# A change to a kernel

A Trainium2 kernel in raw Bass for eight cores. Each change is traced through the code before it is run; then its result is given, and at the end why.

## The inputs

From the reference program:

~~~python
D_MODEL = 1024
BATCH = 4
SEQ = 4096
DEPTH = 1
D_MIX = 2 * D_MODEL
D_POOL = D_MIX // 2
D_MLSTM = D_MIX - D_POOL
POOL_WINDOWS = (2, 4, 8, 16)
N_POOL_GROUPS = len(POOL_WINDOWS)
POOL_GROUP_DIM = D_POOL // N_POOL_GROUPS
N_HEADS = 4
HEAD_DIM = D_MLSTM // N_HEADS
QKV_BLOCK = 4
N_QKV_BLOCKS = D_MLSTM // QKV_BLOCK
CONV_WIDTH = 5
CHUNK = 128
N_DIRS = 2
EPS = 1e-6
NEG_INF = -1e30
def setup_inputs(seed: int = 0) -> dict:
    key = jax.random.key(seed)
    ks = jax.random.split(key, 20)
    nrm = jax.random.normal
    f32 = jnp.float32
    x = nrm(ks[0], (BATCH, SEQ, D_MODEL), f32)
    norm_in_g = 1.0 + 0.1 * nrm(ks[1], (DEPTH, D_MODEL), f32)
    w_in = nrm(ks[2], (DEPTH, D_MODEL, 2 * D_MIX), f32) * D_MODEL ** -0.5
    pool_w = nrm(ks[3], (DEPTH, N_POOL_GROUPS, POOL_GROUP_DIM, POOL_GROUP_DIM), f32) * POOL_GROUP_DIM ** -0.5
    pool_scale = 1.0 + 0.1 * nrm(ks[4], (DEPTH, D_POOL), f32)
    conv_w = nrm(ks[5], (DEPTH, CONV_WIDTH, D_MLSTM), f32) * CONV_WIDTH ** -0.5
    conv_b = 0.01 * nrm(ks[6], (DEPTH, D_MLSTM), f32)
    w_q = nrm(ks[7], (DEPTH, N_QKV_BLOCKS, QKV_BLOCK, QKV_BLOCK), f32) * QKV_BLOCK ** -0.5
    w_k = nrm(ks[8], (DEPTH, N_QKV_BLOCKS, QKV_BLOCK, QKV_BLOCK), f32) * QKV_BLOCK ** -0.5
    w_v = nrm(ks[9], (DEPTH, N_QKV_BLOCKS, QKV_BLOCK, QKV_BLOCK), f32) * QKV_BLOCK ** -0.5
    w_gates = nrm(ks[10], (DEPTH, N_DIRS, 3 * D_MLSTM, 2 * N_HEADS), f32) * (3 * D_MLSTM) ** -0.5
    b_i = 0.1 * nrm(ks[11], (DEPTH, N_DIRS, N_HEADS), f32)
    b_f = jnp.linspace(3.0, 6.0, N_HEADS, dtype=f32) + 0.1 * nrm(ks[12], (DEPTH, N_DIRS, N_HEADS), f32)
    b_gates = jnp.concatenate([b_i, b_f], axis=-1)
    mh_norm_w = 1.0 + 0.1 * nrm(ks[13], (DEPTH, D_MLSTM), f32)
    skip_w = 1.0 + 0.1 * nrm(ks[14], (DEPTH, D_MLSTM), f32)
    w_out = nrm(ks[15], (DEPTH, D_MIX, D_MODEL), f32) * D_MIX ** -0.5
    norm_out_g = 1.0 + 0.1 * nrm(ks[16], (D_MODEL,), f32)
    return {"x": x, "norm_in_g": norm_in_g, "w_in": w_in, "pool_w": pool_w, "pool_scale": pool_scale,
            "conv_w": conv_w, "conv_b": conv_b, "w_q": w_q, "w_k": w_k, "w_v": w_v,
            "w_gates": w_gates, "b_gates": b_gates, "mh_norm_w": mh_norm_w, "skip_w": skip_w,
            "w_out": w_out, "norm_out_g": norm_out_g}
~~~

## The kernel

This version passes the check below. Parts that the changes do not touch are left out, as marked.

~~~python
import numpy as np
import concourse.bass as bass
import concourse.mybir as mybir
from concourse.bass_utils import run_bass_kernel_spmd
F32 = mybir.dt.float32
BF16 = mybir.dt.bfloat16
AF = mybir.ActivationFunctionType
ALU = mybir.AluOpType
D = 1024
SEQ = 4096
NOWN = 2048
EPS = 1e-6
POOL_WINDOWS = (2, 4, 8, 16)
BAND_AT = [0, 130, 262, 398]
BAND_END_AT = [542, 671, 801, 933]
N_BAND = 1072
N_TPE = 9
def merged(*lists):
    placed = []
    for n, elements in enumerate(lists):
        total = sum(w for w, _ in elements) or 1.0
        at = 0.0
        for j, (w, steps) in enumerate(elements):
            placed.append((at / total, n, j, steps))
            at += w
    placed.sort(key=lambda p: p[:3])
    return [s for p in placed for s in p[3]]
def x_list(tiles):
    out = []
    for x in tiles:
        turn = [("xT", x), ("uTd" if x % 2 else "uTa", x)] if x < N_TPE else [("xtr", x)]
        out.append((1.0, ([("xstat", 5)] if x == 5 else []) + [("xn", x)] + ([("xstat", x + 2)] if x < 3 else []) + ([("xdma", x + 3)] if 5 <= x + 3 < 32 else [])))
        ahead = [("xstat", x + 1)] if 5 <= x < 31 else []
        out.append((1.0, turn + ahead + ([("utst", x // 4)] if x % 4 == 3 and x >= 15 else [])))
    return out
def pace(name, i):
    if name == "px":
        return ("mx", 1 + i // 4, 1 + 2 * (i % 4))
    if name == "pz":
        return ("mx", 3 + i // 4, 1 + 2 * (i % 4))
    if name == "mz":
        return ("conv", 7, i)
    if i < 4:
        return ("mx", 7, 2 * i)
    return ("U", 0, 28 + (i - 4) // 4, i % 4)
WO_ROWS = (12, 13, 14, 15, 9, 10, 11, 0, 1, 2, 3)
def paced(steps, names):
    behind = {}
    for name, n in names:
        for i in range(n):
            behind.setdefault(pace(name, i), []).append(("wld", name, i))
    return [s for st in steps for s in [st] + behind.get(st, [])]
# ... lines 53 to 71 left out
def kv_list(T):
    turn = [(0.5, [("cT", T), ("cTa" if T % 2 else "cTd", T)])]
    return turn + [(0.5, [("vt", T, 0)]), (0.5, [("vt", T, 1), ("va1", T)] + ([("vrst", T)] if T >= 16 else []))]
def scan_list(d, T, kv=()):
    upd = T != (31 if d == 0 else 16)
    out = [(0.6, [("S", 0, T), ("srst", T)])] + list(kv) if d == 0 else []
    def u(h):
        return [("U", d, T, h), ("X", d, T, h)] if upd else []
    def cb(h):
        return [("cb", d, T, h)] if upd else []
    def ev(j):
        return [("hf", T, j)] if d == 0 else [("ho", T, 2 * j), ("ho", T, 2 * j + 1)]
# ... lines 84 to 95 left out
        for T in range(4 * b, 4 * b + 4):
# ... lines 97 to 103 left out
    for T in range(4 * b, 4 * b + 4):
        out += scan_list(0, T, kv_list(T + 1) if T % 4 != 3 else ())
    return out
def px_elements(T):
    return [(1.75, [("px", T, 0)]), (1.75, [("px", T, 1)])]
def bulk_list(p):
    first, second = px_elements(2 * p + 1), px_elements(2 * p) if p >= 8 else []
    if p == 15:
        return first + second + [(1.75, [("mz", p, j)] + ([("wld", "wo2")] if j == 3 else [])) for j in range(4)]
    out = first + [(1.75, [("pz", p + 1, 0)]), (1.75, [("pz", p + 1, 1)])]
    out += [(0.35, [("band", p + 1, 0)]), (1.75, [("pz", p + 1, 2)]), (0.35, [("band", p + 1, 1)]), (1.75, [("pz", p + 1, 3)])]
    if p == 7:
        return out + [(0.35, [("band", 8, 2)]), (0.35, [("band", 8, 3)])]
    out += [(0.0, [("ldu", p - 1)]), (0.35, [("band", p + 1, 2)]), second[0], (0.35, [("band", p + 1, 3)]), second[1]]
    return out + [(1.75, [("mz", p, j)]) for j in range(4)]
LENGTH = {"mx": 1.73, "conv": 1.08, "q": 0.25, "gate": 1.6, "gc": 0.7, "vt": 0.22, "cT": 0.45, "S": 0.45, "B": 0.67, "U": 0.25,
# ... lines 120 to 142 left out
    def spread(start, length, elements):
        total, at, out = sum(w for w, _ in elements), 0.0, []
        for w, steps in elements:
            out.append((start + length * at / total, steps))
            at += w
        return out
# ... lines 149 to 154 left out
        for T in range(4 * b, 4 * b + 4):
# ... lines 156 to 164 left out
    def ready(st):
        if st[0] == "U":
            return max(pd, state.get(("vt", st[2]), 0.0))
        if st[0] == "B":
            return max(bb, state.get((0, st[2] - 1, 2 * st[3] + 1), 0.0), state.get(("vt", st[2]), 0.0), state.get(("S", st[2]), 0.0))
        if st[0] == "gc":
            return state.get(("gate", st[1]), 0.0)
        if st[0] == "vt":
            return state.get(("gc", st[1] // 4), 0.0)
        return 0.0
    def first(steps):
        return next((st for st in steps if st[0] in LENGTH), None)
    def allowed(steps):
        return all(n in placed for st in steps for n in needs(st))
# ... lines 179 to 181 left out
        queue = (scan, fill, gates, tiles)[n]
        if n in (0, 2) and first(queue[0][1]) and ready(first(queue[0][1])) > now:
            n = next((m for at, m in heads if m == 1 and at < heads[0][0] + 0.12 or m == 0 and n == 2 and not ready(first(scan[0][1]) or ("none",)) > now), n)
        steps = (scan, fill, gates, tiles)[n].pop(0)[1]
# ... lines 186 to 202 left out
def fa_list(T):
    return [(2.5, [("bn", T)]), (2.0, [("rs", T)]), (0.5, [("nm", T)]), (2.5, [("hn", T)]), (2.8, [("sct", T)]),
            (1.5, [("hT", T), ("ymt", T)]), (5.0, [("ym", T)])]
def fb_list(T):
    return [(3.5, [("wo", T, 0), ("oo", T, 0)]), (4.5, [("wo", T, 1), ("oo", T, 1)]), (1.5, [("osq", T)]), (1.0, [("os", T)]),
            (1.0, [("outt", T), ("outst", T)])]
def last_tiles(bulk):
    pieces = [s for _, e in bulk for s in e]
    assert sorted(pieces) == sorted([("px", 15, i) for i in range(2)] + [(n, 8, j) for n in ("pz", "band") for j in range(4)]), pieces
    placed = [(0.0, [("ldx", 17), ("ldh", 16), ("ldct", 16)])]
    for T, at in ((17, (0.1, 1.2, 2.8, 4.6, 5.8, 7.2, 8.4)), (16, (9.2, 10.0, 10.3, 11.8, 12.6, 13.0, 14.0))):
        placed += [(t, e) for t, (_, e) in zip(at, scan_list(1, T))]
    for T, at in ((18, (0.0, 0.2, 2.6, 2.7, 3.0, 6.3, 8.6)), (17, (9.0, 10.9, 13.4, 13.5, 14.0, 16.0, 18.2)),
                  (16, (14.6, 16.8, 18.4, 18.5, 19.0, 21.5, 24.5))):
        placed += [(t, e) for t, (_, e) in zip(at, fa_list(T))]
    for T, at in ((19, (2.0, 7.0, 10.5, 12.2, 14.0)), (18, (19.5, 23.0, 27.0, 27.2, 29.0)), (17, (26.8, 30.4, 34.2, 34.4, 36.5))):
        placed += [(t, e) for t, (_, e) in zip(at, fb_list(T))]
    placed += [(14.1, [("ldx", 16)])]
    placed += [(t, [("px", 15, i)]) for i, t in enumerate((0.3, 5.0))]
    placed += [(t, [("pz", 8, j)]) for j, t in enumerate((10.3, 12.0, 14.2, 16.5))]
    placed += [(t, [("band", 8, j)]) for j, t in enumerate((13.6, 16.0, 18.3, 18.8))]
    placed += [(34.0, [("wo", 16, 0), ("oo", 16, 0)]), (37.0, [("osqh", 0), ("osh",)]), (37.5, [("wo", 16, 1), ("oo", 16, 1), ("osqh", 1), ("os", 16)])]
    placed += [(40.0, [("outth", 0), ("outsth", 0), ("outth", 1), ("outsth", 1)])]
    return [s for _, e in sorted(placed, key=lambda p: p[0]) for s in e]
def fold_lists(b):
    if b == 0:
        return [(1.0, [])] + [(0.3, [("bdt", i)]) for i in range(24, 32)]
    if b == 1:
        return [(1.5, [("aq", h), ("aqev", h)]) for h in range(2)] + [(0.5, [("ldpw",)])]
    if b == 2:
        return [(1.0, [("pws", g)]) for g in range(4)]
    if b == 3:
        return [(1.0, [("pfold", i)]) for i in range(16)]
    return []
def order():
    folds = [[("bdt", 8 * n + cc) for n in range(3)] for cc in range(8)]
    steps = [("xdma", x) for x in range(5)] + [("gdiag",), ("cd", 0), ("cd", 1), ("xstat", 0), ("grow", 0), ("grow", 1)]
    steps += [s for f in folds[:5] for s in f] + [("xstat", 1), ("fold", 0), ("fold", 1)]
    for x in range(5):
        steps += [s for _, e in x_list([x]) for s in e]
        steps += {0: [("wld", "mx", 1)], 2: [("wld", "mx", 2), ("wld", "mx", 3)]}.get(x, [])
        if x == 0:
            steps += [s for f in folds[5:] for s in f]
        if x < 3:
            steps += [("fold", 2 * x + 2), ("fold", 2 * x + 3)]
    steps += [("foldev",)]
    for b in range(5):
        tiles = x_list([x for x in range(4 * b + 5, 4 * b + 9) if x < 32])
        tiles = [(6.0, [])] + tiles + [(0.5, [])] if b == 0 else tiles + [(1.5, [])]
        steps += merged(a_list(b), b_list(b - 1) if b > 0 else [], tiles, fold_lists(b))
    bulk = []
    for p in range(13, 6, -1):
        bulk += bulk_list(p)
    steps += scan_blocks()
    share = sum(w for w, _ in bulk) / 14
    steps = paced(steps, (("px", 8), ("pz", 8), ("mz", 8), ("out", len(WO_ROWS))))
    steps += [("ldx", 30), ("ldx", 29)]
    for T in range(31, 16, -1):
        steps += [("ldc", T - 1), ("ldqv", T - 1)]
        if T == 17:
            return steps + last_tiles(bulk)
        if T == 30:
            steps += [("ldx", 31)]
        if 16 <= T <= 28:
            steps += [("ldx", T)]
        if T == 30:
            steps += [("ldh", 29)]
        if 17 <= T <= 29:
            steps += [("ldh", T - 1)]
        if T >= 17:
            steps += [("ldct", T - 1)]
        part, w = [], 0.0
        if T >= 30:
            part = bulk_list(14)[8:14] if T == 31 else bulk_list(14)[14:]
        while T < 30 and bulk and (w + bulk[0][0] / 2 <= share * 1.001 or T == 16):
            part.append(bulk.pop(0))
            w += part[-1][0]
        steps += merged(scan_list(1, T) + ([(6.0, [])] if T <= 17 else []), fa_list(T + 1) if T < 31 else [], fb_list(T + 2) if 16 < T < 30 else [], part)
def mm_drain(st):
    kind = st[0]
    return {"grow": ("act", "grow"), "cT": ("act", "cTa") if kind == "cT" and st[1] % 2 else ("dve", "cTd"), "xT": ("dve", "uTd") if kind == "xT" and st[1] % 2 else ("act", "uTa"), "mx": ("act", "mx"),
            "conv": ("act", "conv"), "q": ("dve", "q"), "gate": ("dve", "gb1"), "gc": ("act", "gx"), "vt": ("act", "vt"), "S": ("dve", "SR"), "px": ("act", "px"),
            "pz": ("act", "pz"), "mz": ("act", "mz"), "band": ("dve", "band"), "hT": ("dve", "ymt"), "wo": ("dve", "oo"),
            "aq": ("dve", "aqev"), "pfold": ("act", "pfold")}.get(kind)
class Plan:
    def __init__(self, steps):
        self.steps = steps
        self.nth, self.total = {}, {}
        self.use, self.freed = {}, {"mm": [], "pd": [], "bb": []}
        for st in steps:
            self.total[st[0]] = self.total.get(st[0], 0) + 1
            assert st not in self.nth, st
            self.nth[st] = self.total[st[0]]
            if st[0] == "S":
                self.nth[("SR",) + st[1:]] = self.nth[st]
            kind = st[0]
            if kind == "fold" and st[1] == 0:
                self.take("pd", ("fold",), "dve", ("foldev",))
            elif mm_drain(st):
                engine, drain = mm_drain(st)
                self.take("mm", st, engine, (drain,) + st[1:])
            elif kind == "UU":
                self.take("pd" if st[2] % 2 == 0 else "bb", st, "dve", ("X1",) + st[1:])
            elif kind == "U":
                self.take("pd", st, "dve", ("X",) + st[1:])
            elif kind == "B" and st[1] == 0:
                self.take("bb", st, "dve", ("hf",) + st[2:])
            elif kind == "B":
                self.take("bb", st, "dve", ("ho", st[2], 2 * st[3] + 1))
    def take(self, ring, st, engine, drain):
        self.use[st] = len(self.freed[ring])
        self.freed[ring].append((engine, drain))
class Lane:
    def __init__(self, name, eng, sems, plan):
        self.name, self.eng, self.sems, self.plan = name, eng, sems, plan
        self.seen = {}
    def wait_ge(self, sem, n):
        if n > self.seen.get(sem, 0):
            self.eng.wait_ge(self.sems[sem], n)
            self.seen[sem] = n
    def after(self, engine, *step):
        self.wait_ge(engine + "_" + step[0], self.plan.nth[step])
class Sems(dict):
    def __init__(self, nc):
        super().__init__()
        self.nc = nc
    def __missing__(self, name):
        self[name] = self.nc.alloc_semaphore(name="s_" + name)
        return self[name]
class K:
    pass
def bank_free(pe, ring, depth, st):
    u = pe.plan.use[st]
    if u >= depth:
        engine, drain = pe.plan.freed[ring][u - depth]
        pe.after(engine, *drain)
def mm(lane, k, *st):
    return k.MM[lane.plan.use[st] % 4]
def build_program():
    nc = bass.Bass("TRN2", target_bir_lowering=False)
    k = K()
    def din(name, shape, dt=F32):
        return nc.dram_tensor(name, shape, dt, kind="ExternalInput").ap()
# ... lines 346 to 358 left out
    k.out = nc.dram_tensor("out", [NOWN, D], F32, kind="ExternalOutput").ap()
    def dscr(name, shape, dt):
        return nc.dram_tensor(name, shape, dt, kind="Internal").ap()
# ... lines 362 to 369 left out
    def area(size):
        o = at[0]
        at[0] += (size + 31) // 32 * 32
        return o
    def sb(name, shape, dt, offset):
        return nc.alloc_sbuf_tensor_at("sb_" + name, shape, dt, offset=offset)
    def fresh(name, shape, dt):
        n = 1
        for s in shape[1:]:
            n *= s
        return sb(name, shape, dt, area(n * (4 if dt == F32 else 2)))
# ... lines 381 to 407 left out
    k.CS = [fresh(f"cs{h}", [128, 2, 257], F32) for h in range(4)]
    k.ST = [fresh(f"st{i}", [128, 4, 128], BF16) for i in range(2)]
    k.SR = fresh("sr", [128, 4, 128], BF16)
    k.JUNK = fresh("junk", [128, D], BF16)
    o_cb, o_hf = area(4 * 2 * 1056), area(12352)
    k.CB = [[sb(f"cb{i}_{h}", [128, 2, 257], BF16, o_cb + (i * 4 + h) * 1056) for h in range(4)] for i in range(2)]
    k.HF = [sb(f"hf{i}", [128, D], F32, o_hf + i * 4096) for i in range(2)]
    k.VAR = [sb(f"var{i}", [128, 4, 257], BF16, o_hf + 8192 + i * 2080) for i in range(2)]
    k.HF3 = [k.HF[1], k.HF[0], sb("hf3_2", [128, D], F32, o_hf + 8192)]
    k.BDT = sb("bdt", [128, 24, 128], F32, o_cb)
# ... lines 418 to 433 left out
    k.HN = sb("hn", [128, D], BF16, o + 14336)
    k.CT3 = [sb("ct3_0", [128, D], BF16, o + 16384)]
    o = area(33280)
    k.UT = [sb(f"ut{i}", [128, 8, 528], BF16, o + i * 8448) for i in range(2)]
# ... lines 438 to 450 left out
    k.SMZ = [sb(f"smz{i}", [128, 8, 256], BF16, o + i * 4096) for i in range(2)]
    k.CT3.append(sb("ct3_1", [128, D], BF16, o_gin + 2048))
    k.C3 = [sb(f"c3_{i}", [128, 8, 128], BF16, o + 8192 + i * 2048) for i in range(3)]
    o = area(16384)
    k.QTB = [sb(f"qtb{i}", [128, 4, 8, 128], BF16, o + i * 8192) for i in range(2)]
    k.Q3 = [sb(f"q3_{i}", [128, 8, 128], BF16, o + 8192 + i * 2048) for i in range(2)]
    k.YM = [sb(f"ym{i}", [128, 8, 128], BF16, o + 12288 + i * 2048) for i in range(2)]
    k.WPXT = sb("w_pxt", [128, 8, D], BF16, o)
    o_yp = o
    o = area(8192)
    k.XT += [sb(f"xt{i}", [128, D], F32, o + (i - 3) * 4096) for i in (3, 4)]
    k.CT = [sb(f"ct{i}", [128, D], BF16, o + i * 2048) for i in range(4)]
    k.OO = [sb(f"oo{i}", [128, D], F32, o + i * 4096) for i in range(2)] + [sb("oo2", [128, D], F32, o_oo2)]
    o = area(8320)
    k.VAF = [sb(f"vaf{i}", [128, 4, 257], BF16, o + i * 2080) for i in range(4)]
    k.VA3 = [sb(f"va3_{i}", [128, 4, 257], BF16, o + 4096 + i * 2080) for i in range(2)]
    k.YPT = [sb(f"ypt{i}", [128, 8, 256], BF16, o_yp + i * 4096) for i in range(2)] + [sb("ypt2", [128, 8, 256], BF16, o)]
    k.MM = [nc.alloc_psum_tensor(f"ps_mm{i}", [128, 512], F32) for i in range(4)]
    k.BB = nc.alloc_psum_tensor("ps_bb", [128, 2, 512], F32)
    k.PD = nc.alloc_psum_tensor("ps_pd", [128, 2, 512], F32)
# ... lines 471 to 474 left out
    sp_program(Lane("sp", nc.sync, sems, plan), k)
# ... lines 476 to 482 left out
def nth_of(T, ring):
    return len([t for t in range(16, T + 1) if t % ring == T % ring])
def sp_program(sp, k):
# ... lines 486 to 488 left out
    for kind, *a in sp.plan.steps:
# ... lines 490 to 524 left out
        elif kind == "qst":
            b = a[0]
            sp.after("dve", "q", b, 7)
            e.dma_start(out=k.Q_s[b - 4, :, :].rearrange("p (t c q) -> p t c q", c=8, q=128),
                        in_=k.QTB[b % 2][:, :, :, :]).then_inc(s[f"qst{b % 2}"], 16)
        elif kind == "srst":
            T = a[0]
            sp.after("dve", "SR", 0, T)
            e.dma_start(out=k.SR_s[T - 16, :, :].rearrange("p (h t) -> p h t", t=128), in_=k.SR[:, :, :]).then_inc(s["srst"], 16)
        elif kind == "vrst":
            T = a[0]
            sp.wait_ge("pool_vr", T - 15)
            e.dma_start(out=k.VAR_s[T - 16, :, :].rearrange("p (h e) -> p h e", e=257),
                        in_=k.VAR[T % 2][:, :, :]).then_inc(s[f"vrst{T % 2}"], 16)
        elif kind == "hfst":
            T = a[0]
# ... lines 541 to 547 left out
        elif kind == "ldu":
            p = a[0]
            if p >= 13:
                sp.after("pe", "conv", 6, 7)
                sp.after("pe", "gate", 6)
                sp.after("pe", "vt", 27, 1)
                sp.after("pool", "halo", 7)
            if p <= 12:
                sp.after("pe", "pz", p + 2, 3)
                sp.after("pe", "mz", p + 2, 3)
            if p == 7:
                sp.wait_ge("utst1", 16)
                e.dma_start(out=k.UTP[1][:, :, 128:256], in_=k.UT15_s[:, :, :]).then_inc(s["ldu1"], 16)
            else:
                b = p // 2
                sp.wait_ge(f"utst{b % 2}", {4: 32, 5: 48, 6: 64, 7: 80}[b])
                e.dma_start(out=k.UTP[p % 2][:, :, :], in_=k.UT_s[b - 4, :, p % 2, :, :]).then_inc(s[f"ldu{p % 2}"], 16)
        elif kind == "ldc":
            T = a[0]
            b, i = T // 4, T % 4
            if T >= 28:
                sp.after("pe", "S", 0, 31)
                sp.after("pe", "gate", 7)
                sp.wait_ge("cst1", 32)
            if T <= 28:
                sp.after("pool", "ym", T + 3)
            sp.wait_ge(f"cst{b % 2}", 16 * ((b - 4) // 2 + 1))
            e.dma_start(out=k.C3[T % 3][:, :, :], in_=k.C_s[b - 4, :, i * 1024:(i + 1) * 1024].rearrange("p (c q) -> p c q", q=128)).then_inc(s[f"ldc{T % 3}"], 16)
        elif kind == "ldqv":
            T = a[0]
            b, i = T // 4, T % 4
            sp.after("pe", "B", 0, 31, 1)
            sp.wait_ge("qst1", 32)
            if T <= 29:
                sp.after("pe", "B", 1, T + 2, 1)
            sp.wait_ge(f"qst{b % 2}", 16 * ((b - 4) // 2 + 1))
            e.dma_start(out=k.Q3[T % 2][:, :, :], in_=k.Q_s[b - 4, :, i * 1024:(i + 1) * 1024].rearrange("p (c q) -> p c q", q=128)).then_inc(s[f"ldqv{T % 2}"], 16)
            sp.after("pe", "U", 0, 30, 3)
            if T <= 29:
                sp.after("pe", "U", 1, T + 2, 3)
            sp.wait_ge(f"vrst{T % 2}", 16 * nth_of(T, 2))
            e.dma_start(out=k.VA3[T % 2][:, :, :], in_=k.VAR_s[T - 16, :, :].rearrange("p (h e) -> p h e", e=257)).then_inc(s[f"ldqv{T % 2}"], 16)
            sp.wait_ge("srst", 16 * (T - 15))
            e.dma_start(out=k.ST[T % 2][:, :, :], in_=k.SR_s[T - 16, :, :].rearrange("p (h t) -> p h t", t=128)).then_inc(s[f"ldqv{T % 2}"], 16)
        elif kind == "ldct":
            T = a[0]
            sp.after("pe", "vt", 31, 1)
            sp.after("dve", "xn", 31)
            if T <= 29:
                sp.after("pe", "U", 1, T + 2, 3)
            sp.wait_ge(f"ldc{T % 3}", 16 * (ldx_nth(T) - (1 if T % 3 == 1 else 0)))
            e.dma_start_transpose(out=k.CT3[T % 2][:].rearrange("p (c q) -> p c q", q=128),
                                  in_=k.C3[T % 3][:, :, :].rearrange("p c q -> p (c q)")).then_inc(s[f"ldqv{T % 2}"], 16)
        elif kind == "ldh":
            T = a[0]
            if T == 29:
                sp.wait_ge("vrst0", 128)
                sp.wait_ge("vrst1", 128)
                sp.after("pe", "B", 1, 31, 1)
                sp.after("pe", "U", 1, 31, 3)
            else:
                sp.after("act", "hn", T + 3)
                sp.after("dve", "bn", T + 3)
            sp.wait_ge(f"hfst{T % 2}", 16 * nth_of(T, 2))
            e.dma_start(out=k.HF3[(31 - T) % 3][:], in_=k.HF_s[T - 16, :, :]).then_inc(s[f"ldh{(31 - T) % 3}"], 16)
        elif kind == "ldx":
            T = a[0]
            if T == 31:
                sp.after("pe", "U", 1, 31, 3)
            elif T == 30:
                sp.after("pe", "U", 0, 30, 3)
            elif T == 29:
                sp.after("pe", "vt", 31, 1)
                sp.after("pe", "gate", 7)
                sp.after("pe", "conv", 7, 7)
            else:
                sp.wait_ge(f"outst{T % 3}", 16 * ldx_nth(T + 3))
            e.dma_start(out=k.OO[T % 3][:], in_=k.xl[T * 128:(T + 1) * 128, :]).then_inc(s[f"ldx{T % 3}"], 16)
        elif kind == "outsth":
            half = a[0]
            cols = slice(half * 512, (half + 1) * 512)
            sp.after("dve", "outth", half)
            e.dma_start(out=k.out[0:128, cols], in_=k.OO[1][:, cols]).then_inc(s["outst1"], 16)
        elif kind == "outst":
            T = a[0]
            sp.after("dve", "outt", T)
            e.dma_start(out=k.out[(T - 16) * 128:(T - 15) * 128, :], in_=k.OO[T % 3][:]).then_inc(s[f"outst{T % 3}"], 16)
def ct_free(lane, T):
    if T < 4:
        lane.after("dve", "xn", 4)
    elif T < 20:
        lane.after("pe", "UU", T // 4 - 1 if T < 16 else 3, 3)
    else:
        lane.after("pe", "U", 0, T - 4, 3)
def c_of(lane, k, T):
    if T == 31:
        lane.after("act", "conv", 7, 7)
        return k.CTB[1][:, 3, :, :]
    lane.wait_ge(f"ldc{T % 3}", 16 * (ldx_nth(T) - (1 if T % 3 == 1 else 0)))
    return k.C3[T % 3]
def qv_of(lane, k, T):
    if T == 31:
        lane.after("dve", "q", 7, 7)
        lane.wait_ge("pool_vr", 16)
        lane.after("dve", "SR", 0, 31)
        lane.after("act", "cTa", 31)
        return k.QTB[1][:, 3, :, :], k.VAR[1], k.CT[3], k.SR
    lane.wait_ge(f"ldqv{T % 2}", 64 * ((31 - T) // 2 + (1 - T % 2)))
    return k.Q3[T % 2], k.VA3[T % 2], k.CT3[T % 2], k.ST[T % 2]
def ldx_nth(T):
    return len([t for t in range(T, 32) if t % 3 == T % 3])
def xt_of(x):
    return x if x in (3, 4) else x % 3
def xt_nth(x):
    return len([t for t in range(x + 1) if xt_of(t) == xt_of(x)])
def wait_turned(lane, x):
    if x < N_TPE:
        lane.after(*(("dve", "uTd", x) if x % 2 else ("act", "uTa", x)))
    else:
        lane.wait_ge(f"tr{x % 2}", 16 * sum(2 if t % 4 == 0 else 1 for t in range(N_TPE + (x - N_TPE) % 2, x + 1, 2)))
def wait_u(lane, x):
    wait_turned(lane, x)
    if x >= 1:
        wait_turned(lane, x - 1)
def pool_program(pool, k):
    s, e = pool.sems, pool.eng
    w_in_v = k.w_in.rearrange("(kc p) c -> p kc c", p=128)
    w_out_v = k.w_out.rearrange("(k p) d -> p k d", p=128)
    load_w_mx(pool, k, w_in_v, 0)
    e.memset(k.ONE[:], 1.0).then_inc(s["pool_one"], 1)
    e.memset(k.MH[:], -0.5).then_inc(s["pool_mh"], 1)
    e.memset(k.SUF[:, 3, :], 0.0).then_inc(s["pool_suf3"], 1)
    pool.wait_ge("pool_mh", 1)
    for kind, *a in pool.plan.steps:
        if kind == "xstat":
            x = a[0]
            c = (x % 4) * 4
            pool.after("act", "xstat", x)
            if x >= 4:
                pool.after("dve", "xn", x - 4)
            e.tensor_scalar_add(out=k.SSR[:, c + 1:c + 2], in0=k.SSR[:, c:c + 1], scalar1=EPS).then_inc(s["pool_xms"], 1)
            pool.wait_ge("pool_xms", x + 1)
            e.tensor_tensor(out=k.SSR[:, c + 2:c + 3], in0=k.SSR[:, c + 1:c + 2], in1=k.MH[:, 0:1],
                            op=ALU.pow).then_inc(s["pool_xstat"], 1)
        elif kind == "cd":
            j = a[0]
            pool.wait_ge("dve_idb", 1)
            pool.wait_ge("c_sm", 16)
            e.tensor_tensor(out=k.CD[:, j * 5:(j + 1) * 5, :], in0=k.IDB[:, :].unsqueeze(1).broadcast_to([128, 5, 128]),
                            in1=k.CW[:, j * 5:(j + 1) * 5].unsqueeze(2).broadcast_to([128, 5, 128]), op=ALU.mult).then_inc(s["pool_cd"], 1)
        elif kind == "edge":
            if a[0] == 0:
                e.memset(k.MXT[0][:, :, 0:2], 0.0).then_inc(s["pool_edge"], 1)
            else:
                pool.after("pe", "conv", 5, 7)
                pool.after("pe", "gate", 5)
                pool.after("pe", "vt", 23, 1)
                e.memset(k.MXT[1][:, :, 514:516], 0.0).then_inc(s["pool_edge"], 1)
        elif kind == "halo":
            b = a[0]
            pool.after("act", "mx", b - 1, 7)
# ... lines 709 to 724 left out
        elif kind == "va1":
            T = a[0]
# ... lines 727 to 733 left out
                                op=ALU.mult).then_inc(s["pool_va"], 1)
            else:
                ga = k.GA[:, T - 16, :].unsqueeze(2)
                e.tensor_copy(out=k.VAF[i][:, :, 256:257], in_=ga[:, 0:4, :])
                e.tensor_tensor(out=k.VAF[i][:, :, 0:256], in0=k.VAR[T % 2][:, :, 0:256], in1=ga[:, 0:4, :].broadcast_to([128, 4, 256]),
                                op=ALU.mult).then_inc(s["pool_va"], 1)
                e.tensor_copy(out=k.VAR[T % 2][:, :, 256:257], in_=ga[:, 4:8, :])
                pool.wait_ge("pool_va", T + 1)
                e.tensor_tensor(out=k.VAR[T % 2][:, :, 0:256], in0=k.VAR[T % 2][:, :, 0:256], in1=ga[:, 4:8, :].broadcast_to([128, 4, 256]),
                                op=ALU.mult).then_inc(s["pool_vr"], 1)
        elif kind == "wld":
            if a[0] == "mx":
                pool.wait_ge("xt2" if a[1] == 1 else "xt4", 16)
                load_w_mx(pool, k, w_in_v, a[1])
            elif a[0] == "wo2":
                pool.wait_ge("utst1", 80)
                pool.after("pe", "pz", 15, 3)
                pool.after("pe", "mz", 15, 3)
                e.dma_start(out=k.WO[:, 4:9, :], in_=w_out_v[:, 4:9, :], max_dma_last_dim=4096).then_inc(s["c_wo"], 16)
            else:
                name, i = a
                pool.after("pe", *pace(name, i))
                if name == "px":
                    e.dma_start(out=k.WPXT[:, i, :], in_=k.w_pxT[i * 128:(i + 1) * 128, :], max_dma_last_dim=4096).then_inc(s["c_wpxt"], 16)
                elif name == "pz":
                    if i == 0:
                        e.dma_start(out=k.BND[:], in_=k.bands[:, :], max_dma_last_dim=4096).then_inc(s["c_bnd"], 16)
                    e.dma_start(out=k.WPZ[:, i, :], in_=w_in_v[:, i, D:2 * D], max_dma_last_dim=4096).then_inc(s["c_wpz"], 16)
                elif name == "mz":
                    pool.after("pe", "mx", 7, 7)
                    e.dma_start(out=k.WMZ[:, i, :], in_=w_in_v[:, i, 3 * D:4 * D], max_dma_last_dim=4096).then_inc(s["c_wmz"], 16)
                else:
                    row = WO_ROWS[i]
                    wait_u(pool, 31)
                    pool.after("dve", "xn", 31)
                    if row < 4:
                        pool.wait_ge("utst0", 64)
                    e.dma_start(out=k.WO[:, row, :], in_=w_out_v[:, row, :], max_dma_last_dim=4096).then_inc(s["c_wo"], 16)
        elif kind == "rs":
            T = a[0]
            pool.after("dve", "bn", T)
            if T < 31:
                pool.after("act", "hn", T + 1)
            n = 31 - T
            e.tensor_scalar_add(out=k.RS[:, 0:4], in0=k.MV[:, :, 1], scalar1=EPS).then_inc(s["pool_rs1"], 1)
            pool.wait_ge("pool_rs1", n + 1)
            e.tensor_tensor(out=k.RS[:, 4:8], in0=k.RS[:, 0:4], in1=k.MH[:, 0:4], op=ALU.pow).then_inc(s["pool_rs"], 1)
        elif kind == "sct":
            T = a[0]
            c = c_of(pool, k, T)
            if T == 31:
                pool.wait_ge("cst1", 32)
            else:
                pool.wait_ge(f"ldqv{T % 2}", 64 * ((31 - T) // 2 + (1 - T % 2)))
            e.tensor_tensor(out=c[:, :, :], in0=c[:, :, :], in1=k.SKIP.unsqueeze(2).broadcast_to([128, 8, 128]),
                            op=ALU.mult).then_inc(s["pool_sct"], 1)
        elif kind == "ym":
            T = a[0]
            p, t = T // 2, (T % 2) * 128
            pool.after("pool", "sct", T)
            pool.after("dve", "ymt", T)
            e.tensor_tensor(out=k.TT[:, :, :], in0=k.TT[:, :, :], in1=c_of(pool, k, T)[:, :, :], op=ALU.add).then_inc(s["pool_tadd"], 1)
            pool.wait_ge("pool_tadd", 32 - T)
            pool.after("act", "mz", p, 3)
            if T <= 29:
                pool.after("pe", "wo", T + 2, 1)
            else:
                pool.after("pe", "B", 0, 31, 1)
                pool.wait_ge("qst1", 32)
            e.tensor_tensor(out=k.YM[T % 2][:, :, :], in0=k.TT[:, :, :], in1=k.SMZ[p % 2][:, :, t:t + 128], op=ALU.mult).then_inc(s["pool_ym"], 1)
        elif kind == "osh":
            pool.after("act", "osqh", 0)
            e.tensor_scalar(out=k.SS[:, 6:7], in0=k.SS[:, 4:5], scalar1=1.0 / D, scalar2=EPS,
                            op0=ALU.mult, op1=ALU.add).then_inc(s["pool_osh"], 1)
        elif kind == "os" and a[0] == 16:
            pool.after("act", "osqh", 1)
            pool.after("dve", "outt", 17)
            e.tensor_scalar(out=k.SS[:, 7:8], in0=k.SS[:, 5:6], scalar1=1.0 / D, scalar2=None, op0=ALU.mult).then_inc(s["pool_os1"], 1)
            pool.after("pool", "osh")
            pool.wait_ge("pool_os1", 16)
            e.tensor_tensor(out=k.SS[:, 1:2], in0=k.SS[:, 6:7], in1=k.SS[:, 7:8], op=ALU.add).then_inc(s["pool_os1"], 1)
            pool.wait_ge("pool_os1", 17)
            e.tensor_tensor(out=k.SS[:, 2:3], in0=k.SS[:, 1:2], in1=k.MH[:, 0:1], op=ALU.pow).then_inc(s["pool_os"], 1)
        elif kind == "os":
            T = a[0]
            n = 31 - T
            pool.after("act", "osq", T)
            if T < 31:
                pool.after("dve", "outt", T + 1)
            e.tensor_scalar(out=k.SS[:, 1:2], in0=k.SS[:, 0:1], scalar1=1.0 / D, scalar2=EPS,
                            op0=ALU.mult, op1=ALU.add).then_inc(s["pool_os1"], 1)
            pool.wait_ge("pool_os1", n + 1)
            e.tensor_tensor(out=k.SS[:, 2:3], in0=k.SS[:, 1:2], in1=k.MH[:, 0:1], op=ALU.pow).then_inc(s["pool_os"], 1)
def load_w_mx(pool, k, w_in_v, j):
    pool.eng.dma_start(out=k.WMX[:, :, j * 256:(j + 1) * 256], in_=w_in_v[:, :, 2 * D + j * 256:2 * D + (j + 1) * 256],
                       max_dma_last_dim=4096).then_inc(pool.sems[f"c_wmx{j}"], 16)
def vaf_free(lane, T):
    if 4 <= T < 20:
        lane.after("pe", "UU", T // 4 - 1 if T < 16 else 3, 3)
    elif T >= 20:
        lane.after("pe", "B", 0, T - 4, 1)
        lane.after("pe", "U", 0, T - 4, 3)
def var_free(lane, T):
    if T >= 18:
        lane.wait_ge(f"vrst{T % 2}", 16 * nth_of(T - 2, 2))
    else:
        lane.after("pe", "gc", 3)
        lane.after("pe", "pfold", 15)
def act_program(act, k):
    s, e = act.sems, act.eng
    for kind, *a in act.plan.steps:
# ... lines 845 to 863 left out
        elif kind == "cTa":
            T = a[0]
            act.after("pe", "cT", T)
            ct_free(act, T)
            e.activation(out=k.CT[T % 4][:], in_=mm(act, k, "cT", T).bitcast(BF16)[:, :], func=AF.Copy).then_inc(s["act_cTa"], 1)
        elif kind == "grow":
            half = a[0]
# ... lines 871 to 906 left out
        elif kind == "gx":
            b = a[0]
            GP = mm(act, k, "gc", b)
# ... lines 910 to 941 left out
        elif kind == "vt":
# ... lines 943 to 946 left out
            else:
                var_free(act, T)
            dst = k.VAF[T % 4] if T < 16 else k.VAR[T % 2]
            e.activation(out=dst[:, 2 * half:2 * half + 2, 0:256], in_=mm(act, k, kind, *a)[:].rearrange("p (h e) -> p h e", e=256),
                         func=AF.Copy).then_inc(s["act_vt"], 1)
# ... lines 952 to 984 left out
        elif kind == "hn":
            T = a[0]
# ... lines 987 to 1001 left out
        elif kind == "osq":
            T = a[0]
# ... lines 1004 to 1008 left out
def wait_ut_free(lane, x):
    b = x // 4
    if b == 2:
        lane.after("pe", "mxh", 7)
    elif b > 2:
        lane.after("pe", "mx", b - 2, 7)
    if b >= 5:
        lane.wait_ge(f"utst{b % 2}", {5: 16, 6: 32, 7: 48}[b])
def dve_program(dve, k):
    s, e = dve.sems, dve.eng
    for kind, *a in dve.plan.steps:
# ... lines 1020 to 1038 left out
        elif kind == "cTd":
            T = a[0]
            dve.after("pe", "cT", T)
            ct_free(dve, T)
            e.tensor_copy(out=k.CT[T % 4][:], in_=mm(dve, k, "cT", T).bitcast(BF16)[:, :]).then_inc(s["dve_cTd"], 1)
        elif kind == "gdiag":
            dve.wait_ge("c_idf", 16)
# ... lines 1046 to 1069 left out
        elif kind == "q":
# ... lines 1071 to 1076 left out
            else:
                dve.after("pe", "pfold", 15)
            e.tensor_copy(out=k.QTB[b % 2][:, :, cc, :], in_=mm(dve, k, kind, *a)[:].rearrange("p (t q) -> p t q", q=128)).then_inc(s["dve_q"], 1)
        elif kind == "gb1":
            b = a[0]
# ... lines 1082 to 1086 left out
        elif kind == "gz":
            b = a[0]
            GP = mm(dve, k, "gc", b)
# ... lines 1090 to 1122 left out
        elif kind == "S":
# ... lines 1124 to 1128 left out
            scores = mm(dve, k, "S", d, T)[:].rearrange("p (h t) -> p h t", t=128)
            e.tensor_tensor(out=k.ST[T % 2][:, :, :], in0=scores, in1=k.LF.unsqueeze(1).broadcast_to([128, 4, 128]),
                            op=ALU.mult).then_inc(s["dve_S"], 1)
            dve.wait_ge("srst", 16 * (T - 16))
            e.tensor_tensor(out=k.SR[:, :, :], in0=scores, in1=k.LR.unsqueeze(1).broadcast_to([128, 4, 128]),
                            op=ALU.mult).then_inc(s["dve_SR"], 1)
        elif kind == "dn":
# ... lines 1136 to 1164 left out
        elif kind == "ho":
            T, h = a
            HF = k.HF3[(31 - T) % 3]
# ... lines 1168 to 1174 left out
        elif kind == "bn":
            T = a[0]
            HF = k.HF3[(31 - T) % 3]
# ... lines 1178 to 1187 left out
        elif kind == "nm":
            T = a[0]
# ... lines 1190 to 1192 left out
        elif kind == "ymt":
            T = a[0]
# ... lines 1195 to 1216 left out
        elif kind == "oo":
            T, half = a
            cols = slice(half * 512, (half + 1) * 512)
            dve.after("pe", "wo", T, half)
            dve.wait_ge(f"ldx{T % 3}", 16 * ldx_nth(T))
            e.tensor_tensor(out=k.OO[T % 3][:, cols], in0=mm(dve, k, "wo", T, half)[:], in1=k.OO[T % 3][:, cols], op=ALU.add).then_inc(s["dve_oo"], 1)
        elif kind == "outth":
# ... lines 1224 to 1230 left out
        elif kind == "outt":
            T = a[0]
# ... lines 1233 to 1238 left out
def ypt_of(p):
    return (15 - p) % 3
def u_of(lane, k, p):
    if p == 15:
        wait_u(lane, 31)
        return k.UT[1][:, :, 256:512]
    lane.wait_ge(f"ldu{p % 2}", 16 * ((15 - p) // 2 + (1 if p % 2 == 0 else 0)))
    return k.UTP[p % 2]
def pe_program(pe, k):
    s, e = pe.sems, pe.eng
    for st in pe.plan.steps:
# ... lines 1250 to 1260 left out
        elif kind == "cT":
            T = a[0]
# ... lines 1263 to 1337 left out
                e.matmul(ps[:, 32:64], lhsT=k.ONES, rhs=k.SPL[:, :, :], start=True, stop=True).then_inc(s["pe_gc"], 1)
        elif kind == "vt":
            T, half = a
            b, i = T // 4, T % 4
            pe.after("act", "mx", b, 7)
            if b == 0:
                pe.after("act", "mxh", 7)
            else:
                pe.after("pool", "halo", b)
            pe.after("dve", "bdt", 31)
            ps = mm(pe, k, *st)
            for c4 in range(4):
                cc = half * 4 + c4
                op = e.matmul(ps[:, c4 * 128:(c4 + 1) * 128], lhsT=k.MXT[b % 2][:, cc, 2 + i * 128:130 + i * 128], rhs=k.BDV[:, cc, :],
                              start=True, stop=True)
            op.then_inc(s["pe_vt"], 1)
        elif kind == "UU":
            b, h = a
            bank_free(pe, "pd" if h % 2 == 0 else "bb", 1, st)
            pair = k.PD if h % 2 == 0 else k.BB
            pe.after("dve", "cTd", 4 * b + 2)
            pe.after("act", "cTa", 4 * b + 3)
            pe.wait_ge("pool_va", 4 * b + 4)
            for i in range(4):
                for dc in range(2):
                    op = e.matmul(pair[:, dc, 0:257], lhsT=k.CT[i][:, h * 256 + dc * 128:h * 256 + (dc + 1) * 128], rhs=k.VAF[i][:, h, :],
                                  start=(i == 0), stop=(i == 3))
            op.then_inc(s["pe_UU"], 1)
        elif kind == "S":
            d, T = a
            b, i = T // 4, T % 4
            pe.after("act", "conv", b, 7)
            pe.after("dve", "q", b, 7)
            c, q = k.CTB[b % 2][:, i, :, :], k.QTB[b % 2][:, i, :, :]
            ps = mm(pe, k, *st)
            for h in range(4):
                for dc in range(2):
                    op = e.matmul(ps[:, h * 128:(h + 1) * 128], lhsT=c[:, 2 * h + dc, :], rhs=q[:, 2 * h + dc, :], start=(dc == 0), stop=(dc == 1))
            op.then_inc(s["pe_S"], 1)
        elif kind == "B":
            d, T, j = a
            b, i = T // 4, T % 4
            bank_free(pe, "bb", 1, st)
            inter = not (d == 1 and T == 31)
            before = T - 1 if d == 0 else T + 1
            if inter:
                pe.after("act", "cb", d, before, 2 * j + 1)
            if d == 0:
                pe.wait_ge("pool_va", T + 1)
                pe.after("dve", "S", d, T)
                va, q, sc = k.VAF[T % 4], k.QTB[b % 2][:, i, :, :], k.ST[T % 2]
            else:
                q, va, _, sc = qv_of(pe, k, T)
            for h in (2 * j, 2 * j + 1):
                op = e.matmul(k.BB[:, h % 2, 0:257], lhsT=sc[:, h, :], rhs=va[:, h, :], start=True, stop=not inter)
                if inter:
                    for dc in range(2):
                        op = e.matmul(k.BB[:, h % 2, 0:257], lhsT=q[:, 2 * h + dc, :], rhs=k.CB[before % 2][h][:, dc, :], start=False, stop=(dc == 1))
            op.then_inc(s["pe_B"], 1)
        elif kind == "U":
            d, T, h = a
            bank_free(pe, "pd", 1, st)
            if d == 0:
                pe.wait_ge("pool_va", T + 1)
                pe.after(*(("act", "cTa", T) if T % 2 else ("dve", "cTd", T)))
                ct, va = k.CT[T % 4], k.VAF[T % 4]
            else:
                _, va, ct, _ = qv_of(pe, k, T)
            for dc in range(2):
                op = e.matmul(k.PD[:, dc, 0:257], lhsT=ct[:, h * 256 + dc * 128:h * 256 + (dc + 1) * 128], rhs=va[:, h, :], start=True, stop=True)
            op.then_inc(s["pe_U"], 1)
        elif kind == "fold":
            cc = a[0]
            pe.wait_ge("c_wg", 16)
            pe.after("dve", "bdt", 16 + cc)
            ps = k.PD[:, 0, :]
            e.matmul(ps[:, cc * 16:(cc + 1) * 16], lhsT=k.BDT[:, cc, :], rhs=k.WG[:, cc, :], start=True, stop=False)
            e.matmul(ps[:, cc * 16:(cc + 1) * 16], lhsT=k.BDT[:, 8 + cc, :], rhs=k.WG[:, 8 + cc, :], start=False, stop=True)
            e.matmul(ps[:, 128 + cc * 16:144 + cc * 16], lhsT=k.BDT[:, 16 + cc, :], rhs=k.WG[:, 16 + cc, :],
                     start=True, stop=True).then_inc(s["pe_fold"], 1)
        elif kind == "aq":
            h = a[0]
            pe.after("dve", "bdt", 23)
            ps = mm(pe, k, *st)
            for c4 in range(4):
                cc = 4 * h + c4
                op = e.matmul(ps[:, c4 * 128:(c4 + 1) * 128], lhsT=k.BDT[:, cc, :], rhs=k.BDT[:, 8 + cc, :], start=True, stop=True)
            op.then_inc(s["pe_aq"], 1)
        elif kind == "pfold":
            i = a[0]
            dt, half = i // 2, i % 2
            pe.wait_ge("c_wpxt", 128)
            pe.after("dve", "pws", 3)
            ps = mm(pe, k, *st)
            for g in (2 * half, 2 * half + 1):
                for k2 in range(2):
                    op = e.matmul(ps[:, (g % 2) * 256:(g % 2 + 1) * 256], lhsT=k.WPXT[:, 2 * g + k2, dt * 128:(dt + 1) * 128],
                                  rhs=k.PWS[:, 2 * g + k2, :], start=(k2 == 0), stop=(k2 == 1))
            op.then_inc(s["pe_pfold"], 1)
        elif kind == "px":
            T, half = a
            u = u_of(pe, k, T // 2)
            pe.after("act", "pfold", 15)
            ps = mm(pe, k, *st)
            for kc in range(8):
                op = e.matmul(ps[:], lhsT=u[:, kc, (T % 2) * 128:(T % 2 + 1) * 128], rhs=k.WPX[:, kc, half * 512:(half + 1) * 512],
                              start=(kc == 0), stop=(kc == 7))
            op.then_inc(s["pe_px"], 1)
        elif kind in ("pz", "mz"):
            p, j = a
            u = u_of(pe, k, p)
            pe.wait_ge("c_w" + kind, 128)
            w = k.WPZ if kind == "pz" else k.WMZ
            ps = mm(pe, k, *st)
            for c2 in range(2):
                cc = 2 * j + c2
                for kc in range(8):
                    op = e.matmul(ps[:, c2 * 256:(c2 + 1) * 256], lhsT=w[:, kc, cc * 128:(cc + 1) * 128], rhs=u[:, kc, :],
                                  start=(kc == 0), stop=(kc == 7))
            op.then_inc(s["pe_" + kind], 1)
# ... lines 1458 to 1467 left out
                def part(t, lo, hi, col):
                    return e.matmul(ps[:, o + lo:o + hi], lhsT=k.PX[t % 5][:, cc * 128:(cc + 1) * 128], rhs=k.BND[:, col:col + hi - lo],
                                    start=(c2 == 0 and t == 2 * p), stop=(c2 == 1 and t == 2 * p - 1), skip_group_check=True)
# ... lines 1471 to 1478 left out
        elif kind == "hT":
            T = a[0]
# ... lines 1481 to 1516 left out
def _pvec(v):
    return np.ascontiguousarray(np.asarray(v, np.float32).reshape(-1, 128).T)
_CACHE = {}
def _prep_inputs(x, norm_in_g, w_in, pool_w, pool_scale, conv_w, conv_b, w_q, w_k, w_v, w_gates, b_gates,
# ... lines 1521 to 1534 left out
    bcast = np.concatenate([np.tile(v[None, :], (128, 1)) for v in (f(norm_out_g), f(pool_scale)[0])], 1)
    maps = []
    for core in range(8):
# ... lines 1538 to 1546 left out
        small = np.concatenate([_pvec(f(conv_b)[0]), _pvec(f(mh_norm_w)[0]), _pvec(f(skip_w)[0]), np.ascontiguousarray(np.transpose(cw.reshape(5, 8, 128), (2, 1, 0)).reshape(128, 40)),
                                np.tile(bias16[None, :], (128, 1)), _pvec(f(norm_in_g)[0])], 1)
# ... lines 1549 to 1561 left out
    for core in range(8):
# ... lines 1563 to 1570 left out
~~~

## The check

Each version is built for the chip and then run in the instruction-level simulator with its race detector on. The run must end, and the outputs must be finite and agree with the reference within bounds. A version can fail by a data race, a semaphore race, a deadlock, NaN or inf, wrong values, a read of memory that it has not written, or a refusal by the build. The simulator fills memory that was never written with NaN and refuses most reads of bytes that still belong to an earlier tile.

## Change 1, to the kernel above

~~~diff
--- before.py
+++ after.py
@@ -258,18 +258,16 @@
     steps = paced(steps, (("px", 8), ("pz", 8), ("mz", 8), ("out", len(WO_ROWS))))
     steps += [("ldx", 30), ("ldx", 29)]
     for T in range(31, 16, -1):
-        steps += [("ldc", T - 1), ("ldqv", T - 1)]
+        steps += ([("ldx", 31)] if T == 29 else []) + [("ldc", T - 1), ("ldqv", T - 1)]
         if T == 17:
             return steps + last_tiles(bulk)
-        if T == 30:
-            steps += [("ldx", 31)]
         if 16 <= T <= 28:
             steps += [("ldx", T)]
         if T == 30:
             steps += [("ldh", 29)]
         if 17 <= T <= 29:
             steps += [("ldh", T - 1)]
-        if T >= 17:
+        if 17 <= T <= 30:
             steps += [("ldct", T - 1)]
         part, w = [], 0.0
         if T >= 30:
@@ -597,7 +595,7 @@
                 sp.after("pe", "U", 1, T + 2, 3)
             sp.wait_ge(f"ldc{T % 3}", 16 * (ldx_nth(T) - (1 if T % 3 == 1 else 0)))
             e.dma_start_transpose(out=k.CT3[T % 2][:].rearrange("p (c q) -> p c q", q=128),
-                                  in_=k.C3[T % 3][:, :, :].rearrange("p c q -> p (c q)")).then_inc(s[f"ldqv{T % 2}"], 16)
+                                  in_=k.C3[T % 3][:, :, :].rearrange("p c q -> p (c q)")).then_inc(s[f"ldct{T % 2}"], 16)
         elif kind == "ldh":
             T = a[0]
             if T == 29:
@@ -613,7 +611,7 @@
         elif kind == "ldx":
             T = a[0]
             if T == 31:
-                sp.after("pe", "U", 1, 31, 3)
+                sp.after("pe", "U", 1, 30, 3)
             elif T == 30:
                 sp.after("pe", "U", 0, 30, 3)
             elif T == 29:
@@ -650,10 +648,18 @@
         lane.after("dve", "q", 7, 7)
         lane.wait_ge("pool_vr", 16)
         lane.after("dve", "SR", 0, 31)
+        return k.QTB[1][:, 3, :, :], k.VAR[1], k.SR
+    lane.wait_ge(f"ldqv{T % 2}", 48 * ((31 - T) // 2 + (1 - T % 2)))
+    return k.Q3[T % 2], k.VA3[T % 2], k.ST[T % 2]
+def ct_of(lane, k, T):
+    if T == 31:
         lane.after("act", "cTa", 31)
-        return k.QTB[1][:, 3, :, :], k.VAR[1], k.CT[3], k.SR
-    lane.wait_ge(f"ldqv{T % 2}", 64 * ((31 - T) // 2 + (1 - T % 2)))
-    return k.Q3[T % 2], k.VA3[T % 2], k.CT3[T % 2], k.ST[T % 2]
+        return k.CT[3]
+    if T == 30:
+        lane.after("dve", "cTd", 30)
+        return k.CT[2]
+    lane.wait_ge(f"ldct{T % 2}", 16 * ((31 - T) // 2))
+    return k.CT3[T % 2]
 def ldx_nth(T):
     return len([t for t in range(T, 32) if t % 3 == T % 3])
 def xt_of(x):
@@ -783,8 +789,8 @@
             c = c_of(pool, k, T)
             if T == 31:
                 pool.wait_ge("cst1", 32)
-            else:
-                pool.wait_ge(f"ldqv{T % 2}", 64 * ((31 - T) // 2 + (1 - T % 2)))
+            elif T <= 29:
+                pool.wait_ge(f"ldct{T % 2}", 16 * ((31 - T) // 2))
             e.tensor_tensor(out=c[:, :, :], in0=c[:, :, :], in1=k.SKIP.unsqueeze(2).broadcast_to([128, 8, 128]),
                             op=ALU.mult).then_inc(s["pool_sct"], 1)
         elif kind == "ym":
@@ -1387,7 +1393,7 @@
                 pe.after("dve", "S", d, T)
                 va, q, sc = k.VAF[T % 4], k.QTB[b % 2][:, i, :, :], k.ST[T % 2]
             else:
-                q, va, _, sc = qv_of(pe, k, T)
+                q, va, sc = qv_of(pe, k, T)
             for h in (2 * j, 2 * j + 1):
                 op = e.matmul(k.BB[:, h % 2, 0:257], lhsT=sc[:, h, :], rhs=va[:, h, :], start=True, stop=not inter)
                 if inter:
@@ -1402,7 +1408,8 @@
                 pe.after(*(("act", "cTa", T) if T % 2 else ("dve", "cTd", T)))
                 ct, va = k.CT[T % 4], k.VAF[T % 4]
             else:
-                _, va, ct, _ = qv_of(pe, k, T)
+                _, va, _ = qv_of(pe, k, T)
+                ct = ct_of(pe, k, T)
             for dc in range(2):
                 op = e.matmul(k.PD[:, dc, 0:257], lhsT=ct[:, h * 256 + dc * 128:h * 256 + (dc + 1) * 128], rhs=va[:, h, :], start=True, stop=True)
             op.then_inc(s["pe_U"], 1)
~~~

### Trace

1. Hunks in order.
   - order(): `("ldx", 31)` moves from the T=30 pass to the head of the T=29 pass, and `ldct` is emitted for `17 <= T <= 30`, so `ldct 30` disappears.
   - sp `ldct`: it increments `ldct0`/`ldct1` instead of `ldqv0`/`ldqv1`.
   - sp `ldx` T=31: it waits for `U 1 30 3` instead of `U 1 31 3`; it writes OO[1].
   - qv_of: it returns three values and waits for multiples of 48. The new ct_of returns CT[3], CT[2] or CT3.
   - pool `sct`: T=30 loses its ldqv wait; T<=29 waits on `ldct`.
   - pe `B` and `U` take the new returns.

2. Bytes. The 8192-byte area holds CT[i] at `o + i * 2048` and OO[i] at `o + i * 4096`. OO[0] covers CT[0] and CT[1], OO[1] covers CT[2] and CT[3], and OO[2] is elsewhere at `o_oo2`. XT 3 and 4 share the area, but `xt_of` gives them only tiles 3 and 4, long before. CT[2] is therefore a live operand for `U 1 30`, and its only late overwriter among the printed names is OO[1].

3. Who writes CT[2] before `U 1 30`? `scan_list(0, 29, kv_list(30))` is emitted because 29 % 4 is 1. It contains `("cT", 30), ("cTd", 30)`, and 30 is even, so DVE writes `k.CT[T % 4]` = CT[2]. ct_of waits `lane.after("dve", "cTd", 30)`, which matches. No later tile uses slot 2, since 31 uses slot 3. The layout is the one that forward `U 0 30` reads with the same slices, and T=31 already used CT[3] this way. The content is the unscaled transpose: `sct` scales only the C buffers.

4. Does any load hit CT[2] early? `ldx 30` writes OO[0] after `U 0 30 3`, so it touches only CT[0] and CT[1], whose last readers are U 0 28 and U 0 29. `ldx 29` goes to OO[2]. `ldx 31` writes OO[1] after `sp.after("pe", "U", 1, 30, 3)`. The PE order puts U 1 31 earlier, and the Trainium skill's TensorE page says matmuls complete in program order, so this count also covers the CT[3] reads. The overwrite is closed.

5. Can the moved `ldx 31` stall SP for ever? SP now waits for U 1 30 3 at the head of the T=29 pass, before `ldc 28`. U 1 30 needs ldqv 30 (issued in the T=31 pass), cTd 30, and DVE's X steps through `bank_free`. DVE and Pool work of the T=30 pass belongs to `fa_list(31)` and scan 30. `ho 30` uses HF3[1], which is HF[0], and the printed loads begin only at `ldh 29`. Nothing printed there needs ldc 28 or ldx 31. The first user is `oo 31`, in `fb_list(31)` of the T=29 pass, waiting `ldx1` 16. That load depends only on PE work ahead of it, and no cycle is visible.

6. Counts on `ldqv`. Each `ldqv` step has three DMAs, hence 48. T=30: (0 + 1) * 48 = 48, first even load. T=29: 1 * 48, first odd load. T=28: 2 * 48 = 96, second even load. T=17: 7 * 48 = 336, with odd tiles 29..17 making seven. T=16: (7 + 1) * 48 = 384, with even tiles 30..16 making eight. All agree.

7. Counts on `ldct`. T=29: 16 * 1. T=28: 16 * (3 // 2) = 16, and 28 is now the first even transpose. T=27: 32. T=17: 16 * 7, odd tiles 29..17. T=16: 16 * (15 // 2) = 112, even tiles 28..16 make seven. The T=17 pass returns before its own ldct line, but `last_tiles` emits `("ldct", 16)`, so the count is complete.

8. Could different increments meet one wait? For `ldqv`, the first DMA of T-2 waits `B 1 T 1`, which PE runs only after its 48-multiple wait, so no increment of T-2 mixes with those of T. For `ldct`, T-2 waits `U 1 T 3`, and that U passed ct_of's wait. Pool's `sct T` may wait later than ldct T-2 is issued, but its threshold was already reached before that issue. Each wait is met by one set.

9. Pool at T=30. The removed wait kept `sct` from scaling C3[0] while the transpose read it; that transpose no longer exists. The remaining wait comes from c_of: `ldc0` at 16 * 1, the load of C3[0]. Did the lost wait shield anything else? `rs 30` precedes `sct 30` on Pool and waits on `bn 30`. Its statistics concern tile 30, whose reverse result needs PE's B 1 30 and thus ldqv 30. The DVE waits inside `bn` are left out, but the explicit `ldc0` wait protects the C3[0] bytes by itself.

10. B no longer waits for the transpose. Does C3[T%3] get reloaded under a running transpose? `ldc T-3` waits `ym T`; Pool's `ym T` waits `sct T`; `sct T` for T<=29 waits the full `ldct` count. The 16-per-DMA rule of the Trainium skill's DMA page is respected. For CT3, `ldct T-2` waits `U 1 T 3`, the last reader. T=16 has no U, but sct 16 still waits for its transpose.

11. First writer of the CT3 bytes. CT3[0] is now first written by ldct 28, which keeps `vt 31 1` and `xn 31` and adds U 1 30 3, so its waits are stronger than those of the former ldct 30. CT3[1] by ldct 29 keeps its waits, among them U 1 31 3. Transposes are still all issued from SP here; the issue point of `xtr` is left out. The SP lane drops one explicit U 1 31 wait in ldx 31, yet `ldh 29` and `ldct 29` state it themselves before touching VAR[1] and CT3[1].

12. Operands and names. CT[2] is bf16 SBUF [128, 1024], as CT3 is, and legal as lhsT. `ldct0` and `ldct1` are allocated by `Sems.__missing__`. The printed callers of qv_of unpack three values. Hidden lines of sp_program, kernel and the others are not guessed at.

13. Weighing. No fault followed from any step. The riskiest new access is PE's read of CT[2] in U 1 30 against the OO[1] load, closed by `sp.after("pe", "U", 1, 30, 3)`. The remaining risk is a left-out line that counts the old `ldqv` total. The forecast is that the version passes.

Verdict before the run: it passes the check (chance of passing: 90 in 100).

### Result

The version passed the check.

## Why change 1 passed

A near version failed with a data race:

~~~text
RaceCondition: Single-core race (core 0)
WRITE(sb_c3_1_134) without proper synchronization with prior op READ(sb_c3_1_134) that updates s_ldct0 to 112, but this WRITE only waited on s_ldct0 >= 96. The prior op is SDMA packets on HWDGE queue of SP (qSPDynamicHW) engines 0,1,2,3,4,5,6,7,8,9,10,11,12,13,14,15 (#255 on engine 0).
Prior Instruction I-687 :  SP DmaTransposeAnt out=[dt.bfloat16@sb_ct3_0_111_set:[[1024, 128], [128, 8], [1, 128]]] in=[dt.bfloat16@sb_c3_1_134_set:[[1024, 128], [1, 1024]]] tile_src_rows=16 tile_src_cols=128  update:S[s_ldct0]+=16
[cut]
~~~

From that version to this one:

~~~diff
--- before.py
+++ after.py
@@ -259,9 +259,7 @@
     steps += [("ldx", 30), ("ldx", 29)]
     for T in range(31, 16, -1):
-        steps += [("ldc", T - 1), ("ldqv", T - 1)]
+        steps += ([("ldx", 31)] if T == 29 else []) + [("ldc", T - 1), ("ldqv", T - 1)]
         if T == 17:
             return steps + last_tiles(bulk)
-        if T == 30:
-            steps += [("ldx", 31)]
         if 16 <= T <= 28:
             steps += [("ldx", T)]
@@ -792,6 +790,6 @@
             if T == 31:
                 pool.wait_ge("cst1", 32)
-            else:
-                pool.wait_ge(f"ldqv{T % 2}", 48 * ((31 - T) // 2 + (1 - T % 2)))
+            elif T <= 29:
+                pool.wait_ge(f"ldct{T % 2}", 16 * ((31 - T) // 2))
             e.tensor_tensor(out=c[:, :, :], in0=c[:, :, :], in1=k.SKIP.unsqueeze(2).broadcast_to([128, 8, 128]),
                             op=ALU.mult).then_inc(s["pool_sct"], 1)
~~~

The change takes the transpose's increment off `ldqv0`/`ldqv1` and puts it on `ldct0`/`ldct1`. The delicate place is `sct`, which scales `k.C3[T % 3]` in place while the transpose into CT3 may still be reading those bytes. In the kernel above, the wait for multiples of 64 on `ldqv` covered this, because the transpose was the fourth DMA on that semaphore. Here `elif T <= 29:` with `pool.wait_ge(f"ldct{T % 2}", 16 * ((31 - T) // 2))` covers it; tile 30 has no transpose.

The near version waited only for 48 per tile on `ldqv`, and those three DMAs do not include the transpose. Its message names a read of `sb_c3_1_134` by a DmaTransposeAnt that brings `s_ldct0` to 112. That is the seventh even transpose (28, 26, …, 16), so tile 16, and 16 % 3 = 1. The write had only 96, tile 18's count. The cut message does not show the writer, but in the printed code `sct 16` is the only write of C3[1] that follows this transpose: the transpose itself waits for `ldc 16`, and no later `ldc` exists.

For tiles 17 to 29 a wait through `U 1 T` in `ct_of` likely ordered the scaling anyway. Tile 16 has no `U`, so only Pool's own wait can. The deciding rule comes from the DMA skill page and the message: the full count on the transpose's own semaphore shows it finished reading, and a lower count on it does not.

On a chip. No chip run of this version is shown, and a pass in the simulator leaves that open.

The trace in hindsight. Step 10 decided it: `sct T` for T<=29 waits the full `ldct` count, and "T=16 has no U, but sct 16 still waits for its transpose", which is the access named in the near version's message. Step 7's 112 for tile 16 agrees with that message. Step 13 ranked the CT[2] read against the OO[1] load as riskiest; the near run failed on C3 instead. Steps 5, 9 and 11 rested partly on left-out lines (waits inside `bn`, the issue point of `xtr`); the pass settles in the simulator the doubts over a cycle through `ldx 31` and over an unseen reader of the old `ldqv` total.

To carry over. When a DMA's increment moves to another semaphore, find every instruction that overwrites that DMA's source and check that it now waits on the new one, itself or through another instruction that does, especially at a last tile whose usual consumer is absent.
